# A change to a kernel

A Trainium2 kernel in raw Bass. Each change is traced through the code before it is run; then its result is given, and at the end why.

## The inputs

From the reference program:

~~~python
D_MODEL = 1024
BATCH = 1
SEQ = 256
DEPTH = 1
EPS = 1e-6
GDN_HEADS = 4
GDN_DK = 128
GDN_DV = 128
CONV_K = 4
CHUNK = 64
SWA_HEADS = 8
SWA_DH = 64
DILATED_BRANCHES = ((128, 1), (512, 4), (2048, 16))
SWA_BLOCK = 128
REL_BUCKETS = 32
REL_MAX_DIST = 2048
N_EXPERTS = 32
TOP_K = 4
D_FF = D_MODEL
SWIGLU_LIMIT = 7.0
SWIGLU_ALPHA = 1.702
MOE_BLOCK = 256
IN_WIDTHS = (GDN_HEADS * GDN_DK, GDN_HEADS * GDN_DK, GDN_HEADS * GDN_DV, GDN_HEADS * GDN_DV,
             GDN_HEADS, GDN_HEADS, SWA_HEADS * SWA_DH, SWA_HEADS * SWA_DH, SWA_HEADS * SWA_DH)
IN_DIM = sum(IN_WIDTHS)
CONV_DIM = 2 * GDN_HEADS * GDN_DK + GDN_HEADS * GDN_DV
MIX_WIDTH = GDN_HEADS * GDN_DV + SWA_HEADS * SWA_DH
kernel_name = 'hymba_gdn_dilated_swa_moe'
_drawn_inputs = setup_inputs
def setup_inputs(seed: int = 0) -> dict:
    key = jax.random.key(seed)
    ks = jax.random.split(key, 18)
    f32 = jnp.float32
    L = DEPTH
    nrm = jax.random.normal
    dt = jnp.exp(jax.random.uniform(ks[5], (L, GDN_HEADS), f32, math.log(1e-3), math.log(1e-1)))
    return {
        'x': nrm(ks[0], (BATCH, SEQ, D_MODEL), f32),
        'norm1_w': 1.0 + 0.05 * nrm(ks[1], (L, D_MODEL), f32),
        'w_in': nrm(ks[2], (L, D_MODEL, IN_DIM), f32) * D_MODEL ** -0.5,
        'conv_w': nrm(ks[3], (L, CONV_K, CONV_DIM), f32) * CONV_K ** -0.5,
        'a_log': jnp.log(jax.random.uniform(ks[4], (L, GDN_HEADS), f32, 1.0, 16.0)),
        'dt_bias': dt + jnp.log(-jnp.expm1(-dt)),
        'gdn_norm_w': 1.0 + 0.05 * nrm(ks[6], (L, GDN_DV), f32),
        'q_norm_w': 1.0 + 0.05 * nrm(ks[7], (L, SWA_DH), f32),
        'k_norm_w': 1.0 + 0.05 * nrm(ks[8], (L, SWA_DH), f32),
        'rel_bias': 0.5 * nrm(ks[9], (REL_BUCKETS, SWA_HEADS), f32),
        'w_out': nrm(ks[10], (L, MIX_WIDTH, D_MODEL), f32) * MIX_WIDTH ** -0.5,
        'norm2_w': 1.0 + 0.05 * nrm(ks[11], (L, D_MODEL), f32),
        'w_router': nrm(ks[12], (L, D_MODEL, N_EXPERTS), f32) * D_MODEL ** -0.5,
        'b_router': 0.01 * nrm(ks[13], (L, N_EXPERTS), f32),
        'w_gate_up': nrm(ks[14], (L, N_EXPERTS, D_MODEL, 2 * D_FF), f32) * D_MODEL ** -0.5,
        'b_gate_up': 0.01 * nrm(ks[15], (L, N_EXPERTS, 2 * D_FF), f32),
        'w_down': nrm(ks[16], (L, N_EXPERTS, D_FF, D_MODEL), f32) * D_FF ** -0.5,
        'b_down': 0.01 * nrm(ks[17], (L, N_EXPERTS, D_MODEL), f32),
    }
def setup_inputs(seed=0):
    import zlib
    import numpy as np
    out = dict(_drawn_inputs(seed))
    spreads = {}
    factors = {'k_norm_w': 4.171, 'b_gate_up': 8.0, 'b_down': 8.0}
    for name, (base, spread) in spreads.items():
        noise = np.random.default_rng([zlib.crc32(name.encode()), seed]).standard_normal(out[name].shape)
        drawn = base * np.exp(spread * noise) if base else spread * noise
        out[name] = __import__('jax').numpy.asarray(drawn.astype(out[name].dtype))
    for name, factor in factors.items():
        out[name] = (out[name] * factor).astype(out[name].dtype)
    return out
~~~

## The kernel

This version passes the check below. Parts that the changes do not touch are left out, as marked.

~~~python
import math
from contextlib import ExitStack
import concourse.bass as bass
import numpy as np
from concourse import mybir
ALU = mybir.AluOpType
ACT = mybir.ActivationFunctionType
AX_X = mybir.AxisListType.X
F32 = mybir.dt.float32
I32 = mybir.dt.int32
U32 = mybir.dt.uint32
P = 128
EPS = 1e-6
HG, DK = 4, 128
HS, DH = 8, 64
CONV_K = 4
BRANCHES = ((128, 1), (512, 4), (2048, 16))
REL_BUCKETS, REL_MAX_DIST = 32, 2048
N_EXP, TOP_K = 32, 4
LIMIT, ALPHA = 7.0, 1.702
FINE_BLOCKS = 10
LATE_BLOCKS, LAST_ORDER = 20, 24
END_PIECES = (0, 2, 4, 6, 7)
TABLE_BLOCK = 12
SLOTS = 64
MASKED = -1e30
FAR = 1e30
ABSENT = 1024.0
LOWEST = 3e38
# ... lines 30 to 42 left out
RING = [1, 0, *range(2, 12), "f0", "f1", "f2", "f3"]
LATE_UNITS = {12: 4, 13: 7, 14: 4}
def attention_order():
    text = ("z7 01 11 y8 02 z8 y9 12 z9 y10 13 03 14 z10 04 y11 05 n0 z11 06 f0 f1 15 f2 f3 y12 S0 z12 07 P0 S1 "
            "y13 z13 P1 08 T0 16 S2 09 O0 P2 17 T1 0A S3 O1 P3 0B y14 T2 0C 0M z14 1K s0 O2 S4 18 T3 P4 W0 O3 0N "
            "19 T4 0D 1A S5 O4 1B W1 P5 T5 X0 1C O5 1M X1 w0 1N W2 A0 H0 H1 1D R0 L0 W3 G0 M0 X2")
    names = {str(i): i for i in range(10)} | {"A": 10, "B": 11, "C": 12, "D": 13, "K": "K", "M": "M", "N": "N"}
    return [("gdn", int(w[0]), names[w[1]]) if w[0] in "01" else (w[0], int(w[1:]), None)
            for w in text.split()]
ORDER = attention_order()
PE_STAGES = {1, 2, 3, 4, 5, 6, 7, "K", 8, 9, 10, 11, 12, 13}
DVE_STAGES = PE_STAGES | {"M", "N"}
ACT_STAGES = {3, 4, 5, 7, 8, 9, "M", "N"}
# ... lines 56 to 59 left out
def stage_counts(stages):
    n, out = 0, {}
    for kind, t, s in ORDER:
        if kind == "gdn":
            n += s in stages
            out[t, s] = n
    return out
PE_DONE, DVE_DONE, ACT_DONE = (stage_counts(x) for x in (PE_STAGES, DVE_STAGES, ACT_STAGES))
GDN_SEQ = [(t, s) for kind, t, s in ORDER if kind == "gdn"]
def evacuated(user):
    return (RING + list(LATE_UNITS)).index(user) + 1
def z_bank(user):
    return LATE_UNITS[user] if user in LATE_UNITS else 5 + RING.index(user) % 3
class Tally:
    def __init__(self, eng, sem):
        self.eng, self.sem, self.n = eng, sem, 0
    def mark(self, ins):
        ins.then_inc(self.sem, 1)
        self.n += 1
    def step(self, ins):
        self.mark(ins)
        self.eng.wait_ge(self.sem, self.n)
def hybrid_layer(nc, x, norm1_w, w_in, conv_w, a_log, dt_bias, gdn_norm_w, q_norm_w, k_norm_w,
                 rel_bias, w_out, norm2_w, w_router, b_router, w_gate_up, b_gate_up, w_down,
                 b_down, dist_table, out):
    S, D = x.shape[1], x.shape[2]
    T = S // P
    KT = D // P
    C_GDN = 3 * HG * DK
    C_GATE, C_BA = C_GDN, C_GDN + HG * DK
    C_SWA = C_BA + 2 * HG
    MAXB = N_EXP + (S * TOP_K - N_EXP) // SLOTS + 1
    assert T == 2 and D == 1024 and w_in.shape[2] == C_SWA + 3 * HS * DH
    NB_MAX = MAXB - 1
    TW = S + P
    with ExitStack() as ctx:
        def sb(name, shape, dt=F32):
            return ctx.enter_context(nc.sbuf_tensor(name, shape, dt))
        def sem(name):
            return ctx.enter_context(nc.semaphore(name))
        SLOT = 2048
        ZPAD, ZSWA, MATS = 12 * (S + 4), 3 * T * 512, 6 * 512
        store = sb("store", [P, 4 * SLOT + ZPAD + ZSWA + MATS + 12 * SLOT])
        REST = 4 * SLOT + ZPAD + ZSWA + MATS
        END = REST + 8 * SLOT
        SIDE = END + 2 * SLOT
# ... lines 106 to 113 left out
        qkT = sb("qkT", [P, 2, HS // 2, S])
# ... lines 115 to 154 left out
        MAT = [dict(N=mats[:, 3 * t + 0], L=mats[:, 3 * t + 1], A=mats[:, 3 * t + 2],
                    D=zpm[:, 3 * t + 0], E=zpm[:, 3 * t + 1], F=zpm[:, 3 * t + 2],
                    G=a1m[:, 2 * t], H=a1m[:, 2 * t + 1], I=zswa[:, t], V=zswa[:, 2 + t])
# ... lines 158 to 164 left out
        pad, xgT, gt, up, sg, actT = (cv[:, m] for m in range(6))
# ... lines 166 to 171 left out
        SGT = qk[:, 1, 0:S]
        SEL = [qk[:, 1, S:S + P], rows_sel[:]]
        chosen = SEL
        oh_cur = qk[:, 1, S + T * SLOTS:S + T * SLOTS + SLOTS]
        SG = qk[:, 2, 0:T * 2 * SLOTS].rearrange("p (t s) -> p t s", t=T)
        RM = qk[:, 2, 256:256 + T * MAXB].rearrange("p (t b) -> p t b", t=T)
        GB = qk[:, 2, 256 + T * MAXB:256 + 2 * T * MAXB].rearrange("p (t b) -> p t b", t=T)
# ... lines 179 to 199 left out
        bank = [ctx.enter_context(nc.psum_tensor(f"bank{i}", [P, 512], F32)) for i in range(8)]
        swa_s = [bank[5], bank[6]]
        fd_dram = nc.dram_tensor("bias_by_distance", [HS, P, TW], F32, kind="Internal").ap()
# ... lines 203 to 225 left out
        l2_sq, l2_psum, l2_root, l2_done = sem("l2_sq"), sem("l2_psum"), sem("l2_root"), sem("l2_done")
        gdn_psum, gdn_dve, gdn_act = sem("gdn_psum"), sem("gdn_dve"), sem("gdn_act")
        s_psum, s_max, p_exp, p_ready, pt_psum, pt_ready, o_psum, o_ready = (
            sem(n) for n in ("s_psum", "s_max", "p_exp", "p_ready", "pt_psum", "pt_ready", "o_psum", "o_ready"))
        h_psum, h_ready, h_sq, h_rstd, hn_ready, hT_psum, hT_left, hT_right = (
            sem(n) for n in ("h_psum", "h_ready", "h_sq", "h_rstd", "hn_ready", "hT_psum", "hT_left", "hT_right"))
        lg_psum, lg_max, lg_exp, mask_ready, gates_ready, gT_psum, gT_ready = (
            sem(n) for n in ("lg_psum", "lg_max", "lg_exp", "mask_ready", "gates_ready", "gT_psum", "gT_ready"))
        cnt_psum, nb_ready, end_psum, rank_psum, rt_psum, rt_ready, tab_psum, tab_ready = (
            sem(n) for n in ("cnt_psum", "nb_ready", "end_psum", "rank_psum", "rt_psum", "rt_ready", "tab_psum",
                             "tab_ready"))
        w_used = sem("w_used")
        wgu_used, wdn_used = sem("wgu_used"), sem("wdn_used")
        g_min, sig_ready, act_ready, actT_psum, actT_ready = (
            sem(n) for n in ("g_min", "sig_ready", "act_ready", "actT_psum", "actT_ready"))
        nbl_psum, rmT_ready, gT_made = sem("nbl_psum"), sem("rmT_ready"), sem("gT_made")
        S_ready, SG_ready, oh_ready, SGT_psum, SGT_ready = (
            sem(n) for n in ("S_ready", "SG_ready", "oh_ready", "SGT_psum", "SGT_ready"))
        first_ready = sem("first_ready")
        xgT_psum, xgT_ready, y_ready, acc_done, out_ready = (
            sem(n) for n in ("xgT_psum", "xgT_ready", "y_ready", "acc_done", "out_ready"))
        counts_ready, off_psum, win_ready, pad_ready, chosen_ready, ch_psum, held, xs_ready = (
            sem(n) for n in ("counts_ready", "off_psum", "win_ready", "pad_ready", "chosen_ready", "ch_psum",
                             "held", "xs_ready"))
        up_step, out_left, out_right, st_right = (sem(n) for n in ("up_step", "out_left", "out_right", "st_right"))
        block = ctx.enter_context(nc.Block())
        win = w_in[0].rearrange("(k p) n -> p k n", p=P)
        PIECES = [512, 0, 1024, C_SWA, C_SWA + 512, C_SWA + 1024, C_GATE]
        CONV_AT = {1: 4, 2: 6, 3: 0, 4: 2, 5: 8, 6: 10}
        H_BANK, TURN_BANK, FIRST_BANK = [1, 0, 5, 6], [1, 0, 2, 3], [6, 2]
        L2_SQ = [sc[:, 0], sc[:, 1], a1m[:, 2], a1m[:, 3]]
        L2_BANK = [2, 3, 0, 1]
        def slot_at(slot, odd=0):
            if slot < 4:
                return slot * SLOT + odd * 4 * SLOT
            if slot < 8:
                return REST + (slot - 4) * SLOT + odd * 8 * SLOT
            return REST + (slot - 4) * SLOT
        def piece(j):
            at = slot_at(2 * (j % 4))
            return store[:, at:at + 2 * SLOT].rearrange("p (k n) -> p k n", n=512)
        def heads(ap, h=HG):
            return ap.rearrange("p (h n) -> p h n", h=h)
        def wide(cols, n):
            return cols.unsqueeze(2).to_broadcast([cols.shape[0], cols.shape[1], n])
        def each_head(mask):
            return mask.unsqueeze(1).to_broadcast([P, HG, P])
        def h_rows(t, k):
            return hn[:, t, k * P:(k + 1) * P]
        def expert_tile(e_ap, tile):
            if tile < 4:
                half, m = divmod(tile, 2)
                src = w_gate_up[0][e_ap, half * 4 * P:(half + 1) * 4 * P, :]
                return src.rearrange("a (p m i) n -> p m (a i n)", p=P, m=2)[:, m]
            half = tile - 4
            src = w_down[0][e_ap, half * 4 * P:(half + 1) * 4 * P, :]
            return src.rearrange("a (p c) n -> p (a c n)", p=P)
        def tile_dst(tile, odd=0):
            return store[:, bass.ds(slot_at(2 * tile, odd), 2 * SLOT)]
        def expert_half(e_ap, half):
            src = w_gate_up[0][e_ap, half * 4 * P:(half + 1) * 4 * P, :]
            return src.rearrange("a (p i) n -> p (a i n)", p=P)
        def half_dst(half, odd):
            return store[:, bass.ds(slot_at(4 * half, odd), 4 * SLOT)]
        side = tile_dst(3, 1)
        @block.sync
        def _(sp):
            sp.dma_start(hx[:, 0, :], x[0, 0:P, :]).then_inc(ld_x[0], 16)
            sp.dma_start(hx[:, 1, :], x[0, P:2 * P, :]).then_inc(ld_x[1], 16)
            c0 = PIECES[0]
            sp.dma_start(piece(0)[:, 0:4], win[:, 0:4, c0:c0 + 512]).then_inc(ld_first, 16)
            sp.dma_start(piece(0)[:, 4:], win[:, 4:, c0:c0 + 512]).then_inc(ld_win[0], 16)
            sp.dma_start(dtab, dist_table).then_inc(ld_rel, 16)
            sp.dma_start(cw_rows, conv_w[0].rearrange("i (c p) -> (i c) p", p=P)).then_inc(ld_rel, 16)
            for j, c0 in enumerate(PIECES):
                if j == 0:
                    continue
                if j >= 4:
                    sp.wait_ge(z_psum, 2 * (j - 4) + 3)
                sp.dma_start(piece(j), win[:, :, c0:c0 + 512]).then_inc(ld_win[j % 4], 16)
                if j == 3:
                    sp.wait_ge(dist_ready, 1)
# ... lines 308 to 331 left out
            for c in range(2):
                rows = slice(2 * N_EXP + N_EXP * c, 3 * N_EXP + N_EXP * c)
                sp.dma_start(bdn[rows, :], b_down[0][:, c * 512:(c + 1) * 512]).then_inc(ld_moe, 16)
            sp.wait_ge(pt_psum, 6)
            sp.wait_ge(gdn_dve, DVE_DONE[1, "N"])
# ... lines 337 to 344 left out
            def expert_of(b):
                return sp.value_load(nbl[0:1, bass.ds(b, 1)], min_val=0, max_val=N_EXP - 1)
            def load_down(m, e, off):
                for hf in range(2):
                    sp.wait_ge(wdn_used, 2 * m + (2 * off + hf - 1))
                    sp.dma_start(tile_dst(4 + hf), expert_tile(bass.ds(e, 1), 4 + hf)).then_inc(ld_tile[4 + hf], 16)
            def load_rows(m):
                for i in range(4):
                    sp.wait_ge(wgu_used, 4 * m + i - 3)
                    sp.wait_ge(ld_tile[i], 16 * m + 16)
                    sp.dma_start(tile_dst(i, (m + 1) % 2), expert_tile(slice(m + 1, m + 2), i)).then_inc(ld_tile[i], 16)
# ... lines 356 to 369 left out
            def load_block(m, e, e_next, down_at, whole, off=0, tiled=None):
                odd = sp.value_load(parity[0:1, bass.ds(m + (off + 1), 1)], min_val=0, max_val=1)
                for half in range(2):
# ... lines 373 to 380 left out
                    for i in (2 * half, 2 * half + 1):
                        sp.wait_ge(wgu_used, 4 * m + (4 * off + i - 3))
                        sp.wait_ge(ld_tile[i], 16 * tiled if tiled and i % 2 else 16 * m + (16 * off + 16))
                        sp.dma_start(tile_dst(i, odd), expert_tile(bass.ds(e_next, 1), i)).then_inc(ld_tile[i], 16)
                if down_at == 2:
                    load_down(m, e, off)
# ... lines 387 to 410 left out
            for i, f in enumerate(END_PIECES):
                half, last = f // 4, (END_PIECES + (KT,))[i + 1] - f
                c = slice(f % 4 * D, (f % 4 + last) * D)
                sp.dma_start(dst[half][:, c], src[half][:, c]).then_inc(ld_end[i], 16)
            for t in range(T):
                sp.wait_ge(out_left, t + 1)
# ... lines 417 to 468 left out
        def _(act):
# ... lines 470 to 492 left out
            for dst, src in small:
                act.dma_start(dst, src).then_inc(ld_small, 16)
            z = Tally(act, z_evac)
            def evac(u):
                act.wait_ge(z_psum, {1: 1, 0: 2}.get(u, u + 1))
                src = bank[z_bank(u)]
                if u == 0:
# ... lines 500 to 508 left out
            def flip(u):
                a, t = divmod(u, T)
                act.wait_ge(qkT_psum, u + 1)
                act.wait_ge(dec_dve, 2)
                z.mark(act.activation(qkT[:, a, :, t * P:(t + 1) * P],
                                      heads(bank[z_bank(f"f{u}")][:]), ACT.Copy,
                                      scale=col[:, 17 + a:18 + a]))
            si = Tally(act, silu_ready)
            def silu(u):
                act.wait_ge(conv_ready, u)
                v = conv[:, CONV_AT[u]:CONV_AT[u] + 2, :]
                si.mark(act.activation(v, v, ACT.Silu))
            l2q = Tally(act, l2_sq)
            def square(u):
                act.wait_ge(silu_ready, si.n)
                v = conv[:, CONV_AT[u]:CONV_AT[u] + 2, :].rearrange("p c s -> p (c s)")
                l2q.mark(act.activation(L2_SQ[u - 1], v, ACT.Square))
            da = Tally(act, dec_act)
            er = Tally(act, e_ready)
            def decays(t):
                act.wait_ge(gap_ready, 2 + t)
                er.mark(act.activation(MAT[t]["N"], MAT[t]["N"], ACT.Exp, scale=-1.0))
                er.mark(act.activation(MAT[t]["L"], MAT[t]["L"], ACT.Exp, scale=-1.0))
                er.mark(act.activation(MAT[t]["A"], MAT[t]["A"], ACT.Exp))
# ... lines 533 to 572 left out
            gs, hs, hl, hnr, le = (Tally(act, q) for q in (gsilu, h_sq, hT_left, hn_ready, lg_exp))
            def square_half(t, hf):
                act.wait_ge(h_ready, 2 * t + hf + 1)
                c = slice(hf * 512, (hf + 1) * 512)
                st.step(act.activation(hn[:, t, c], hx[:, t, c], ACT.Square,
                                       accum_out=nrm[:, 0, 2 * t + hf:2 * t + hf + 1]))
            def h_left(t):
                act.wait_ge(hT_psum, 2 * t + 1)
                if t:
                    act.wait_ge(lg_psum, t)
                hl.mark(act.copy(hnT[:, 0:4], heads(bank[TURN_BANK[2 * t]][:])))
            def h_sums(t):
                square_half(t, 0)
                st.step(act.activation(nrm[:, 0, 4 + t:5 + t], nrm[:, 0, 2 * t:2 * t + 1], ACT.Identity,
                                       bias=col[:, 0:1], scale=1.0 / D))
                h_left(t)
                square_half(t, 1)
                hs.mark(act.activation(nrm[:, 1, t:t + 1], nrm[:, 0, 2 * t + 1:2 * t + 2], ACT.Sqrt,
                                       bias=nrm[:, 0, 4 + t:5 + t], scale=1.0 / D))
            def h_normed(t):
                act.wait_ge(h_rstd, t + 1)
                hnr.mark(act.activation(hn[:, t, :].rearrange("q (h i p) -> q h i p", h=2, i=4),
                                        hx[:, t, :].rearrange("q (h p i) -> q h i p", h=2, i=4), ACT.Copy,
                                        scale=nrm[:, 1, 2 + t:3 + t]))
            def exps(t):
                act.wait_ge(lg_max, t + 1)
                le.mark(act.activation(ex[t], lg[t][:, 0:N_EXP], ACT.Exp, bias=nrm[:, 7, t:t + 1]))
            def fetch_table(func):
                st.step(act.activation(nrm[:, 0, 8:9], col[:, 2:3], func))
# ... lines 602 to 650 left out
            def gated(b):
                act.wait_ge(g_min, b + 1)
                act.activation(sg, gt, ACT.Sigmoid, scale=ALPHA).then_inc(sig_ready, 1)
            def evacuate(b):
                act.wait_ge(SGT_psum, b + 1)
                act.copy(SGT, bank[7][:, 0:S]).then_inc(SGT_ready, 1)
            def window(b):
                at8 = act.value_load(win_at[0:1, bass.ds(b, 1)], min_val=0, max_val=KT * S * TOP_K)
                act.wait_ge(wgu_used, 4 * b)
                act.copy(xgT.rearrange("p (i h s) -> p i h s", i=4, h=2),
                         flow[:, bass.ds(at8, KT * SLOTS)].rearrange("p (s h i) -> p i h s", h=2, i=4)
                         ).then_inc(xgT_ready, 1)
            def output(b, src, dst=yb):
                act.wait_ge(wdn_used, 2 * b + 2)
                act.copy(dst, src[:]).then_inc(y_ready, 1)
            def expert_block(b):
                gated(b)
                evacuate(b)
                window(b + 1)
                output(b, bank[7])
# ... lines 671 to 703 left out
            gated(two_less + 1)
            act.wait_ge(SGT_psum, two_less + 2)
            act.copy(SGT_last, bank[6][:, 0:S]).then_inc(SGT_ready, 1)
            output(two_less, bank[7])
# ... lines 708 to 714 left out
        def _(dve):
# ... lines 716 to 719 left out
            def rstd_diag(t):
                dve.wait_ge(x_sq, t + 1)
                st.step(dve.reciprocal(nrm[:, 1, 2 + t:3 + t], nrm[:, 1, t:t + 1]))
                dg.mark(dve.tensor_scalar(diag[t], ident[:], nrm[:, 1, 2 + t:3 + t], None, ALU.mult))
            xt = Tally(dve, xnT_ready)
            def turned_x(i):
                t, q = divmod(i, 2)
                dve.wait_ge(xT_psum, i + 1)
                xt.mark(dve.tensor_tensor(xnT[:, 4 * q:4 * q + 4, t * P:(t + 1) * P], heads(bank[i][:]),
                                          wide(w12[:, 4 * q:4 * q + 4], P), ALU.mult))
# ... lines 730 to 815 left out
            def h_add(t):
                for hf in range(2):
                    dve.wait_ge(h_psum, 2 * t + hf + 1)
                    v = hx[:, t, hf * 512:(hf + 1) * 512]
                    hr.mark(dve.tensor_tensor(v, bank[H_BANK[2 * t + hf]][:], v, ALU.add))
            def h_right(t):
                dve.wait_ge(hT_psum, 2 * t + 2)
                hrt.mark(dve.tensor_copy(hnT[:, 4:8], heads(bank[TURN_BANK[2 * t + 1]][:])))
# ... lines 824 to 836 left out
            def place(t):
                dve.wait_ge(rank_psum, t + 1)
                st.step(dve.scalar_tensor_tensor(out=rm[t], in0=bank[7][:, 32 * t:32 * t + N_EXP], scalar=ABSENT,
                                                 in1=gone[t], op0=ALU.add, op1=ALU.add))
                sr.mark(dve.tensor_tensor(SEL[t].rearrange("p (b s) -> p b s", b=2),
                                          iota_p[:, 0:SLOTS].unsqueeze(1).to_broadcast([P, 2, SLOTS]),
                                          wide(rm[t][:, 0:2], SLOTS), ALU.is_equal))
            def shares(t):
                dve.wait_ge(lg_exp, t + 1)
                st.step(dve.tensor_tensor(share[t], ex[t], mask[t], ALU.mult))
                st.step(dve.reduce_sum(nrm[:, 7, 2 + t:3 + t], share[t], AX_X))
                st.step(dve.reciprocal(nrm[:, 7, 4 + t:5 + t], nrm[:, 7, 2 + t:3 + t]))
                st.step(dve.tensor_scalar(gates[t], share[t], nrm[:, 7, 4 + t:5 + t], None, ALU.mult))
            n_exp = 0
            for kind, a, s in ORDER:
# ... lines 852 to 888 left out
                if kind == "gdn":
                    t, m = a, MAT[a]
                    X, Y, Z = bank[2 * t], bank[2 * t + 1], bank[4]
# ... lines 892 to 915 left out
                        st.step(dve.tensor_tensor(heads(m["I"]), heads(Y[:]), wide(gd[:, 10, t], P), ALU.mult))
# ... lines 917 to 924 left out
                            st.mark(dve.tensor_tensor(heads(m["I"]), heads(Y[:]), wide(gd[:, 8, t], P), ALU.mult))
# ... lines 926 to 982 left out
            st.step(dve.reduce_sum(oh4[:, 0:N_EXP], ident[:].rearrange("p (c f) -> p f c", c=4), AX_X))
            dve.tensor_copy(oh_cur, oh4[:, 0:1].to_broadcast([P, SLOTS])).then_inc(oh_ready, 1)
            st.mark(dve.memset(minus_one, -1.0))
            h_add(1)
# ... lines 987 to 990 left out
            def turned_rows(b, half):
                dve.wait_ge(xgT_psum, half + 1)
                fr[half].mark(dve.tensor_tensor((xgT_second if b else xgT).rearrange("p (i h s) -> p i h s", i=4, h=2)[:, :, half],
                                                heads(bank[FIRST_BANK[half]][:])[:, :, SLOTS * b:SLOTS * (b + 1)],
                                                wide(w2p[:, 4 * half:4 * half + 4], SLOTS), ALU.mult))
# ... lines 996 to 999 left out
            def counts():
                for half in range(2):
                    turned_rows(1, half)
                dve.wait_ge(cnt_psum, 1)
                st.step(dve.tensor_copy(cnt, bank[3][0:N_EXP, 0:1]))
                st.step(dve.tensor_scalar(within, ones[0:N_EXP, :], cnt, float(SLOTS), ALU.mult, ALU.min))
                Tally(dve, counts_ready).mark(dve.scalar_tensor_tensor(out=beyond, in0=ones[0:N_EXP, :], scalar=cnt,
                                                                       in1=within, op0=ALU.mult, op1=ALU.subtract))
            def both(f):
                st.mark(f(0))
                st.step(f(1))
# ... lines 1011 to 1024 left out
            cr = Tally(dve, chosen_ready)
            def choose(chunk):
                if chunk:
                    st.step(dve.tensor_scalar(pos4, pos4, -float(P), None, ALU.add))
                both(lambda t: dve.tensor_scalar(chosen[t], iota_p[:], pos4[:, 4 * t:4 * t + 1], None, ALU.is_equal))
                for k in range(1, TOP_K):
                    for t in range(T):
                        ins = dve.scalar_tensor_tensor(out=chosen[t], in0=iota_p[:],
                                                       scalar=pos4[:, 4 * t + k:4 * t + k + 1], in1=chosen[t],
                                                       op0=ALU.is_equal, op1=ALU.add)
                        if k == TOP_K - 1:
                            cr.mark(ins)
                        elif t:
                            st.step(ins)
                        else:
                            st.mark(ins)
            def first_chunk():
                counts()
                positions()
                choose(0)
            xs = Tally(dve, xs_ready)
            hold, hd = (up, sg), Tally(dve, held)
            def sorted_half(chunk, half):
                at = KT * P * chunk
                return flow[:, at:at + KT * P].rearrange("p (s k) -> p k s", k=KT)[:, 4 * half:4 * half + 4]
            def sorted_rows(chunk):
                for half in range(2):
                    dve.wait_ge(ch_psum, 16 if chunk == 7 else 2 * chunk + half + 1)
                    src, w2 = heads(bank[6 - half][:]), wide(w2p[:, 4 * half:4 * half + 4], P)
                    if chunk == 6:
                        hd.mark(dve.tensor_tensor(heads(hold[half]), src, w2, ALU.mult))
                    else:
                        xs.mark(dve.tensor_tensor(sorted_half(chunk, half), src, w2, ALU.mult))
            def expert_block(b, last=False, chunk=None, beside=None, turned=bank[4]):
                if chunk is not None:
                    choose(chunk)
                for t in range(T):
                    ins = dve.tensor_scalar(SG[:, t, :].rearrange("p (a s) -> p a s", a=2),
                                            iota_p[:, 0:SLOTS].unsqueeze(1).to_broadcast([P, 2, SLOTS]),
                                            RM[:, t, bass.ds(b, 1)], GB[:, t, bass.ds(b, 1)],
                                            ALU.is_equal, ALU.mult)
                ins.then_inc(SG_ready, 1)
                if beside is not None:
                    beside()
                dve.wait_ge(wgu_used, 4 * b + 4)
                dve.tensor_scalar(gt, bank[4][:], LIMIT, None, ALU.min).then_inc(g_min, 1)
                dve.tensor_scalar(up, bank[5][:], LIMIT, -LIMIT, ALU.min, ALU.max).then_inc(up_step, 1)
                dve.wait_ge(up_step, 2 * b + 1)
                dve.wait_ge(g_min, b + 1)
                dve.scalar_tensor_tensor(out=up, in0=up, scalar=1.0, in1=gt, op0=ALU.add,
                                         op1=ALU.mult).then_inc(up_step, 1)
                if not last:
                    dve.tensor_copy(oh_cur, oh4[:, bass.ds(b + 1, 1)].to_broadcast([P, SLOTS])
                                    ).then_inc(oh_ready, 1)
                dve.wait_ge(up_step, 2 * b + 2)
                dve.wait_ge(sig_ready, b + 1)
                dve.tensor_tensor(gt.rearrange("q (c r) -> q r c", c=4), up.rearrange("q (r c) -> q r c", c=4),
                                  sg.rearrange("q (r c) -> q r c", c=4), ALU.mult).then_inc(act_ready, 1)
                dve.wait_ge(actT_psum, b + 1)
                dve.tensor_copy(actT_last if last else actT, turned[:]).then_inc(actT_ready, 1)
                if chunk is not None:
                    sorted_rows(chunk)
            expert_block(0, beside=first_chunk)
            sorted_rows(0)
            for b in range(1, FINE_BLOCKS):
                expert_block(b, chunk={1: 1, 3: 2, 5: 3, 7: 4, 8: 5, 9: 6}.get(b))
            choose(7)
            sorted_rows(7)
            dve.wait_ge(held, 2)
            for half in range(2):
                xs.mark(dve.tensor_copy(sorted_half(6, half), heads(hold[half])))
            dve.wait_ge(xs_ready, 16)
            with dve.Fori(FINE_BLOCKS, TABLE_BLOCK) as b:
                expert_block(b)
            g4 = Tally(dve, gates_ready)
            for t in range(T):
                g4.mark(dve.tensor_copy(gates4[t].rearrange("p (c e) -> p c e", c=4),
                                        gates[t].unsqueeze(1).to_broadcast([P, 4, N_EXP])))
            nb = Tally(dve, nb_ready)
            st.step(dve.tensor_scalar(more, cnt, float(SLOTS), None, ALU.is_gt))
            for j in range(2, S // SLOTS):
                ins = dve.scalar_tensor_tensor(out=more, in0=cnt, scalar=float(j * SLOTS), in1=more,
                                               op0=ALU.is_gt, op1=ALU.add)
                (st.step if j < S // SLOTS - 1 else nb.mark)(ins)
            def later_tables():
                dve.wait_ge(end_psum, 1)
                tr = Tally(dve, tab_ready)
                st.mark(dve.tensor_scalar(extra_at, bank[6][0:N_EXP, 443:444], -float(SLOTS), None, ALU.add))
                st.step(dve.tensor_scalar(col[0:N_EXP, 25:27], bank[6][0:N_EXP, 440:442], float(N_EXP), None, ALU.add))
                st.step(dve.tensor_scalar(oh, iota_b[:], beg, None, ALU.is_ge))
                st.step(dve.scalar_tensor_tensor(out=oh, in0=iota_b[:], scalar=end, in1=oh, op0=ALU.is_lt,
                                                 op1=ALU.mult))
                st.step(dve.tensor_scalar(since, iota_b[:], beg, 1.0, ALU.subtract, ALU.add))
                tr.mark(dve.tensor_scalar(nbl[0:1, MAXB:MAXB + 1], bank[6][0:1, 442:443], float(N_EXP), None, ALU.add))
                rt = Tally(dve, rt_ready)
# ... lines 1120 to 1147 left out
        def _(pe):
# ... lines 1149 to 1165 left out
            def ring_bank(user):
                i = RING.index(user)
                if i >= 3:
                    pe.wait_ge(z_evac, i - 2)
                return bank[z_bank(user)]
            def take_shared(step):
                for users, first in ((BANK4, None), (BANK7, ("z", "f2", None))):
                    if step not in users:
                        continue
                    i = users.index(step)
                    kind, a, s = (users[i - 1] if i else first) or ("", 0, None)
                    if kind == "z":
                        pe.wait_ge(z_evac, evacuated(a))
                    elif kind == "gdn":
                        pe.wait_ge(gdn_dve, DVE_DONE[a, s])
                    elif kind:
                        pe.wait_ge(pt_ready if kind == "T" else o_ready, a + 1)
# ... lines 1183 to 1243 left out
            def l2_sum(u):
                if u >= 2:
                    pe.wait_ge(gap_ready, u)
                pe.wait_ge(l2_sq, u + 1)
                l2.mark(mm(bank[L2_BANK[u]][:], ones[:], L2_SQ[u], start=True, stop=True))
# ... lines 1249 to 1263 left out
            def project(i, ks):
                t, hf = divmod(i, 2)
                for k in ks:
                    lhsT = mix_gdn[:, k] if k < HG else mix_swa[:, k - HG]
                    last = mm(bank[H_BANK[i]][:], lhsT[:, t * P:(t + 1) * P],
                              wout[:, k, hf * 512:(hf + 1) * 512], start=k == HG, stop=k == HG - 1)
                return last
            def add_residual(t, hf):
                mm(bank[2 * t + hf][:], ident[:], hx[:, t, 512 * hf:512 * (hf + 1)], start=True, stop=False,
                   skip_group_check=True)
            def add_mixture(t):
                pe.wait_ge(gT_ready, t + 1)
                for hf in range(2):
                    rows = slice(2 * N_EXP + N_EXP * hf, 3 * N_EXP + N_EXP * hf)
                    mm(bank[2 * t + hf][:], gT[t][rows, :], bdn[rows, :], start=False, stop=False,
                       skip_group_check=True)
            ht, lp, rk = (Tally(pe, q) for q in (hT_psum, lg_psum, rank_psum))
            def turn(i):
                t, q = divmod(i, 2)
                pe.wait_ge(h_ready, i + 1)
                for k in range(4):
                    c = (4 * q + k) * P
                    ins = tp(bank[TURN_BANK[i]][:, k * P:(k + 1) * P], hx[:, t, c:c + P], ident[:])
                ht.mark(ins)
            def logits(t, half):
                if half == 0:
                    pe.wait_ge(wr_ready, 1)
                    if t:
                        pe.wait_ge(S_ready, t)
                pe.wait_ge(hT_right if half else hT_left, t + 1)
                for k in range(4 * half, 4 * half + 4):
                    ins = mm(bank[4][:, 32 * t:32 * t + N_EXP], hnT[:, k], wr[:, k, :],
                             start=k == 0, stop=k == KT - 1)
                if half:
                    lp.mark(ins)
            def ranks(t):
                pe.wait_ge(mask_ready, t + 1)
                ins = mm(bank[7][:, 32 * t:32 * t + N_EXP], ustr[:], mask[t], start=t == 0, stop=True,
                         skip_group_check=True)
                if t == 0:
                    ins = mm(bank[7][:, 32:64], ones[:], mask[0], start=False, stop=False, skip_group_check=True)
                rk.mark(ins)
            def gather(t, ks=range(KT)):
                for k in ks:
                    c = (k % 4) * P
                    ins = mm(bank[FIRST_BANK[k // 4]][:, c:c + P], h_rows(t, k), SEL[t],
                             start=t == 0 and k % 4 == 0, stop=t == T - 1, skip_group_check=True)
                return ins
            for kind, a, s in ORDER:
# ... lines 1313 to 1360 left out
                if kind == "gdn":
                    t, m = a, MAT[a]
                    X, Y, Z = bank[2 * t], bank[2 * t + 1], bank[4]
# ... lines 1364 to 1371 left out
                    take_shared((kind, t, s))
                    def product(dst, lhsT, rhs, start=True, stop=True):
                        for h in range(HG):
                            c = slice(h * P, (h + 1) * P)
                            last = mm(dst[:, c], lhsT(h) if callable(lhsT) else lhsT[:, c],
                                      rhs(h) if callable(rhs) else rhs[:, c], start=start, stop=stop)
                        return last
                    def flip(dst, src):
                        for h in range(HG):
                            c = slice(h * P, (h + 1) * P)
                            last = tp(dst[:, c], src(h) if callable(src) else src[:, c], ident[:])
                        return last
# ... lines 1384 to 1487 left out
            def offsets():
                before = ustr[0:N_EXP, 0:N_EXP]
                pe.wait_ge(first_ready, 2)
                pe.wait_ge(xgT_ready, 2)
                pe.wait_ge(counts_ready, 1)
                mm(bank[6][:, 96:96 + 2 * N_EXP], within, ustr[0:N_EXP, 0:2 * N_EXP], start=True, stop=False,
                   skip_group_check=True)
                Tally(pe, off_psum).mark(mm(bank[6][:, 128:128 + N_EXP], beyond, before, start=False, stop=True,
                                            skip_group_check=True))
            def chunk_half(c, half):
                if half == 0:
                    pe.wait_ge(chosen_ready, T * c + T)
                if isinstance(c, int) and c == 7:
                    pe.wait_ge(held, half + 1)
                elif not isinstance(c, int) or c:
                    pe.wait_ge(xs_ready, 2 * c + (half - 1))
                for i in range(4):
                    for t in range(T):
                        ins = mm(bank[6 - half][:, i * P:(i + 1) * P], h_rows(t, 4 * half + i), chosen[t],
                                 start=t == 0, stop=t == T - 1)
                ins.then_inc(ch_psum, 1)
            def combine(final=False, ts=range(T)):
                turned, y = (SGT_last, yb_last) if final else (SGT, yb)
                for t in ts:
                    for hf in range(2):
                        last = mm(bank[2 * t + hf][:], turned[SLOTS * hf:SLOTS * (hf + 1), t * P:(t + 1) * P],
                                  y[SLOTS * hf:SLOTS * (hf + 1), :], start=False, stop=False,
                                  skip_group_check=True)
                        if final:
                            last.then_inc(acc_done, 1)
            def turn_tables():
                pe.wait_ge(gates_ready, T)
                for t in range(T):
                    ins = tp(bank[6][:, t * P:(t + 1) * P], gates4[t], ident[:])
                Tally(pe, gT_psum).mark(ins)
                for t in range(T):
                    ins = tp(bank[6][0:N_EXP, S + t * P:S + (t + 1) * P], rm[t], ident[:])
                Tally(pe, rt_psum).mark(ins)
            def later_blocks():
                pe.wait_ge(nb_ready, 1)
                pe.wait_ge(gT_ready, T)
                pe.wait_ge(rmT_ready, 1)
                mm(bank[6][0:N_EXP, 440:441], ucum[0:N_EXP, 0:N_EXP], more, start=True, stop=True)
                mm(bank[6][0:N_EXP, 441:442], ustr[0:N_EXP, 0:N_EXP], more, start=True, stop=True)
                mm(bank[6][0:N_EXP, 443:444], ustr[0:N_EXP, 0:N_EXP], beyond[:, 0:1], start=True, stop=False)
                mm(bank[6][0:N_EXP, 443:444], ones[0:N_EXP, 0:N_EXP], within[:, 0:1], start=False, stop=True)
                Tally(pe, end_psum).mark(mm(bank[6][0:1, 442:443], ones[0:N_EXP, 0:1], more, start=True, stop=True))
            def block_rows():
                pe.wait_ge(rt_ready, 1)
                pe.wait_ge(tab_ready, 5)
                mm(bank[6][0:1, 320:320 + MAXB], col[0:N_EXP, 8:9], oh, start=True, stop=True)
                mm(bank[6][0:1, 384:384 + MAXB], extra_at, oh, start=True, stop=False)
                Tally(pe, nbl_psum).mark(mm(bank[6][0:1, 384:384 + MAXB], minus_one, ohr, start=False, stop=True))
            def block_tables():
                pe.wait_ge(tab_ready, 7)
                for t in range(T):
                    c = slice(t * MAXB, (t + 1) * MAXB)
                    mm(bank[6][:, c], rmT[:, t], oh, start=True, stop=False)
                    mm(bank[6][:, c], ones[0:N_EXP, :], ohr, start=False, stop=True)
                    mm(bank[6][:, 128 + t * MAXB:128 + (t + 1) * MAXB], gT[t][0:N_EXP, :], oh,
                       start=True, stop=True)
                ins = mm(bank[6][:, 256:256 + MAXB], rep4[:], oh, start=True, stop=True)
                Tally(pe, tab_psum).mark(ins)
            def gate_up(b, odd, whole=False, tiled=None, beside={}):
                early = isinstance(b, int) and b < 2
                rows = xgT_second if early and b else xgT
                if early and not b:
                    pe.wait_ge(ld_moe, 16 * 6)
                pe.wait_ge(oh_ready, b + 1)
                order = [(bank[4], 0, 0), (bank[4], 1, 512), (bank[5], 0, 1024), (bank[5], 1, 1536)]
                for c, (dst, hf, c0) in enumerate(order):
                    mm(dst[SLOTS * hf:SLOTS * (hf + 1), :], oh_cur[N_EXP * c:N_EXP * (c + 1), :],
                       bgu[N_EXP * c:N_EXP * (c + 1), :], start=True, stop=False)
                for k in range(KT):
                    if k % 4 == 0:
                        pe.wait_ge(ld_tile[k // 2], 16 * (b + 1))
                    elif k % 4 == 2 and not whole:
                        pe.wait_ge(ld_tile[k // 2], 16 * tiled if tiled else 16 * (b + 1))
                    if k == 6 and isinstance(b, int) and b == 1:
                        pe.wait_ge(ld_side, 16)
                    if early and k == 0:
                        pe.wait_ge(first_ready, b + 1)
                    elif k == (4 if early else 0):
                        pe.wait_ge(xgT_ready, b + 1)
                    c = (k % 4) * P + (k // 4) * SLOTS
                    for dst, hf, c0 in order:
                        ins = mm(dst[SLOTS * hf:SLOTS * (hf + 1), :], rows[:, c:c + SLOTS],
                                 store[:, slot_at(k, odd) + c0:slot_at(k, odd) + c0 + 512], start=False, stop=k == KT - 1)
                    if k % 2:
                        ins.then_inc(wgu_used, 1)
                    if k in beside:
                        beside[k]()
            def turn_gates(b, dst=bank[7]):
                pe.wait_ge(SG_ready, b + 1)
                for t in range(T):
                    ins = tp(dst[:, t * P:(t + 1) * P], SG[:, t, :], ident[:])
                ins.then_inc(SGT_psum, 1)
            def turn_act(b, dst=bank[4]):
                pe.wait_ge(act_ready, b + 1)
                for c in range(4):
                    ins = tp(dst[:, c * P:(c + 1) * P], gt[:, c * P:(c + 1) * P], ident[:])
                ins.then_inc(actT_psum, 1)
            def turns(b, chunk=None):
                turn_gates(b)
                if chunk is not None:
                    chunk_half(chunk, 0)
                turn_act(b)
                if chunk is not None:
                    chunk_half(chunk, 1)
                pe.wait_ge(actT_ready, b + 1)
                pe.wait_ge(SGT_ready, b + 1)
            def down(b, half, last_at=None):
                last = last_at is not None
                dst, turned = (bank[5], actT_last) if last else (bank[7], actT)
                at = last_at if last else slot_at(8)
                early = isinstance(b, int) and b < 2
                apart = isinstance(b, int) and (b, half) in ((1, 0), (2, 1))
                if apart:
                    pe.wait_ge(ld_extra, 16 * (b + 1))
                elif not last:
                    pe.wait_ge(ld_tile[4 + half], 16 * (b + 1) if early else 16 * b)
                for f in range(4 * half, 4 * half + 4):
                    if last and f in END_PIECES:
                        pe.wait_ge(ld_end[END_PIECES.index(f)], 16)
                    w = store[:, at + f * D:at + (f + 1) * D]
                    if apart:
                        w = extra[:, (f - 4 * half) * D:(f - 4 * half + 1) * D]
                    c = (f % 4) * P + (f // 4) * SLOTS
                    for hf in range(2):
                        ins = mm(dst[SLOTS * hf:SLOTS * (hf + 1), :], turned[:, c:c + SLOTS],
                                 w[:, hf * 512:(hf + 1) * 512], start=f == 0, stop=f == KT - 1)
                ins.then_inc(wdn_used, 1)
            def rest(b, chunk=None):
                turns(b, chunk)
                down(b, 0)
                if isinstance(chunk, int) and chunk == 6:
                    chunk = 7
                    chunk_half(chunk, 0)
                    chunk_half(chunk, 1)
                down(b, 1)
                if chunk is not None:
                    pe.wait_ge(xs_ready, 14 if isinstance(chunk, int) and chunk == 7 else 2 * chunk + 2)
            def expert_block(b, odd, chunk=None):
                gate_up(b, odd)
                pe.wait_ge(y_ready, b)
                combine()
                rest(b, chunk)
            def later_block(b, odd, tiled=None):
                gate_up(b, odd, whole=tiled is None, tiled=tiled)
                pe.wait_ge(y_ready, b)
                combine()
                rest(b)
            def table_block(b, odd):
                turn_tables()
                gate_up(b, odd, whole=True, beside={1: later_blocks, 3: block_rows, 5: block_tables})
                pe.wait_ge(y_ready, b)
                combine()
                for t in range(T):
                    add_mixture(t)
                rest(b)
            def last_two(b, odd):
                gate_up(b, odd, tiled=FINE_BLOCKS + 2)
                pe.wait_ge(y_ready, b)
                combine()
                turn_gates(b)
                turn_act(b, bank[6])
                gate_up(b + 1, 1 - odd, tiled=FINE_BLOCKS + 3)
                pe.wait_ge(actT_ready, b + 1)
                pe.wait_ge(SGT_ready, b + 1)
                down(b, 0)
                turn_gates(b + 1, bank[6])
                turn_act(b + 1)
                down(b, 1)
                pe.wait_ge(actT_ready, b + 2)
                down(b + 1, 0, last_at=slot_at(0, odd))
                down(b + 1, 1, last_at=slot_at(0, odd))
                pe.wait_ge(y_ready, b + 1)
                combine(ts=(0,))
                pe.wait_ge(SGT_ready, b + 2)
                pe.wait_ge(y_ready, b + 2)
                combine(final=True, ts=(0,))
                combine(ts=(1,))
                combine(final=True, ts=(1,))
            gate_up(0, 0, beside={3: offsets})
            for hf in range(2):
                add_residual(1, hf)
            rest(0, 0)
            expert_block(1, 1, 1)
# ... lines 1676 to 1701 left out
_INS = ["x", "norm1_w", "w_in", "conv_w", "a_log", "dt_bias", "gdn_norm_w", "q_norm_w", "k_norm_w", "rel_bias",
        "w_out", "norm2_w", "w_router", "b_router", "w_gate_up", "b_gate_up", "w_down", "b_down"]
def kernel(**inputs):
# ... lines 1705 to 1710 left out
    for name in _INS + ["dist_table"]:
# ... lines 1712 to 1714 left out
        args.append(nc.dram_tensor(f"in_{name}_dram", a.shape, _mybir.dt.from_np(a.dtype), kind="ExternalInput").ap())
    shape = inputs["x"].shape
    args.append(nc.dram_tensor("out_dram", shape, _mybir.dt.float32, kind="ExternalOutput").ap())
# ... lines 1718 to 1721 left out
~~~

## The check

Each version is built for the chip and then run in the instruction-level simulator with its race detector on. The run must end, and the outputs must be finite and agree with the reference within bounds. A version can fail by a data race, a semaphore race, a deadlock, NaN or inf, wrong values, a read of memory that it has not written, or a refusal by the build. The simulator fills memory that was never written with NaN and refuses most reads of bytes that still belong to an earlier tile. The race detector takes semaphore waits and drains, with what follows from them, as order. Queue order serves between TensorE's matmuls and transposes, except in the row-tile case below; on another engine it does not order a compute instruction's write after an earlier compute instruction's read, whatever the distance. It also counts as data races, when nothing orders them, two engines on one PSUM bank and 32-partition quadrant, reads included; two matmuls from different row tiles of one tiling mode into one bank and quadrant; and two Pool instructions in which different Q7 cores both read or both write the same 16 partitions, the cores being counted from each operand's start partition. A wait on an engine's compute instruction covers its earlier compute instructions. Most reads of SBUF or PSUM bytes last written under another tensor's name are refused, padding included.

## Change 1, to the kernel above

~~~diff
--- before.py
+++ after.py
@@ -241,7 +241,7 @@
         nbl_psum, rmT_ready, gT_made = sem("nbl_psum"), sem("rmT_ready"), sem("gT_made")
         S_ready, SG_ready, oh_ready, SGT_psum, SGT_ready = (
             sem(n) for n in ("S_ready", "SG_ready", "oh_ready", "SGT_psum", "SGT_ready"))
-        first_ready = sem("first_ready")
+        first_ready, gate_psum = sem("first_ready"), sem("gate_psum")
         xgT_psum, xgT_ready, y_ready, acc_done, out_ready = (
             sem(n) for n in ("xgT_psum", "xgT_ready", "y_ready", "acc_done", "out_ready"))
         counts_ready, off_psum, win_ready, pad_ready, chosen_ready, ch_psum, held, xs_ready = (
@@ -1058,6 +1058,8 @@
             def expert_block(b, last=False, chunk=None, beside=None, turned=bank[4]):
                 if chunk is not None:
                     choose(chunk)
+                if not isinstance(b, int) or b:
+                    dve.wait_ge(SGT_psum, b)
                 for t in range(T):
                     ins = dve.tensor_scalar(SG[:, t, :].rearrange("p (a s) -> p a s", a=2),
                                             iota_p[:, 0:SLOTS].unsqueeze(1).to_broadcast([P, 2, SLOTS]),
@@ -1066,20 +1068,21 @@
                 ins.then_inc(SG_ready, 1)
                 if beside is not None:
                     beside()
+                dve.wait_ge(gate_psum, b + 1)
+                dve.tensor_scalar(gt, bank[4][:], LIMIT, None, ALU.min).then_inc(g_min, 1)
+                dve.wait_ge(g_min, b + 1)
+                dve.wait_ge(sig_ready, b + 1)
+                dve.tensor_tensor(sg, gt, sg, ALU.mult).then_inc(up_step, 1)
                 dve.wait_ge(wgu_used, 4 * b + 4)
-                dve.tensor_scalar(gt, bank[4][:], LIMIT, None, ALU.min).then_inc(g_min, 1)
                 dve.tensor_scalar(up, bank[5][:], LIMIT, -LIMIT, ALU.min, ALU.max).then_inc(up_step, 1)
-                dve.wait_ge(up_step, 2 * b + 1)
-                dve.wait_ge(g_min, b + 1)
-                dve.scalar_tensor_tensor(out=up, in0=up, scalar=1.0, in1=gt, op0=ALU.add,
-                                         op1=ALU.mult).then_inc(up_step, 1)
+                dve.wait_ge(up_step, 2 * b + 2)
+                dve.scalar_tensor_tensor(out=gt.rearrange("q (c r) -> q r c", c=4),
+                                         in0=up.rearrange("q (r c) -> q r c", c=4), scalar=1.0,
+                                         in1=sg.rearrange("q (r c) -> q r c", c=4), op0=ALU.add,
+                                         op1=ALU.mult).then_inc(act_ready, 1)
                 if not last:
                     dve.tensor_copy(oh_cur, oh4[:, bass.ds(b + 1, 1)].to_broadcast([P, SLOTS])
                                     ).then_inc(oh_ready, 1)
-                dve.wait_ge(up_step, 2 * b + 2)
-                dve.wait_ge(sig_ready, b + 1)
-                dve.tensor_tensor(gt.rearrange("q (c r) -> q r c", c=4), up.rearrange("q (r c) -> q r c", c=4),
-                                  sg.rearrange("q (r c) -> q r c", c=4), ALU.mult).then_inc(act_ready, 1)
                 dve.wait_ge(actT_psum, b + 1)
                 dve.tensor_copy(actT_last if last else actT, turned[:]).then_inc(actT_ready, 1)
                 if chunk is not None:
@@ -1569,10 +1572,15 @@
                         pe.wait_ge(first_ready, b + 1)
                     elif k == (4 if early else 0):
                         pe.wait_ge(xgT_ready, b + 1)
-                    c = (k % 4) * P + (k // 4) * SLOTS
-                    for dst, hf, c0 in order:
-                        ins = mm(dst[SLOTS * hf:SLOTS * (hf + 1), :], rows[:, c:c + SLOTS],
-                                 store[:, slot_at(k, odd) + c0:slot_at(k, odd) + c0 + 512], start=False, stop=k == KT - 1)
+                    parts = {KT - 2: (), KT - 1: [(j, q) for q in (order[:2], order[2:]) for j in (k - 1, k)]}
+                    for j, quarters in parts.get(k, [(k, order)]):
+                        c = (j % 4) * P + (j // 4) * SLOTS
+                        for dst, hf, c0 in quarters:
+                            ins = mm(dst[SLOTS * hf:SLOTS * (hf + 1), :], rows[:, c:c + SLOTS],
+                                     store[:, slot_at(j, odd) + c0:slot_at(j, odd) + c0 + 512], start=False,
+                                     stop=j == KT - 1)
+                        if j == KT - 1 and quarters[0][0] is bank[4]:
+                            ins.then_inc(gate_psum, 1)
                     if k % 2:
                         ins.then_inc(wgu_used, 1)
                     if k in beside:
@@ -1588,12 +1596,11 @@
                     ins = tp(dst[:, c * P:(c + 1) * P], gt[:, c * P:(c + 1) * P], ident[:])
                 ins.then_inc(actT_psum, 1)
             def turns(b, chunk=None):
-                turn_gates(b)
+                turn_act(b)
                 if chunk is not None:
                     chunk_half(chunk, 0)
-                turn_act(b)
-                if chunk is not None:
                     chunk_half(chunk, 1)
+                turn_gates(b)
                 pe.wait_ge(actT_ready, b + 1)
                 pe.wait_ge(SGT_ready, b + 1)
             def down(b, half, last_at=None):
@@ -1649,8 +1656,8 @@
                 gate_up(b, odd, tiled=FINE_BLOCKS + 2)
                 pe.wait_ge(y_ready, b)
                 combine()
+                turn_act(b, bank[6])
                 turn_gates(b)
-                turn_act(b, bank[6])
                 gate_up(b + 1, 1 - odd, tiled=FINE_BLOCKS + 3)
                 pe.wait_ge(actT_ready, b + 1)
                 pe.wait_ge(SGT_ready, b + 1)
~~~

### Trace

**Step 1. The hunks.**
- Semaphores: `gate_psum` is added beside `first_ready`.
- DVE `expert_block`, top: a wait `SGT_psum >= b` now stands before the writes of `SG`, unless b is the integer 0.
- DVE `expert_block`, body: `gt` is read out of `bank[4]` after `gate_psum >= b + 1`. `sg` becomes gt*sg, `up` comes from `bank[5]` after `wgu_used`, and one `scalar_tensor_tensor` writes `gt`. `up_step` still gets two increments per block, and the `oh_cur` copy moves after `act_ready`.
- PE `gate_up`: k = 6 issues nothing. k = 7 issues slots 6 and 7 into `bank[4]`, then 6 and 7 into `bank[5]`.
- PE `turns`: the order becomes `turn_act`, both chunk halves, `turn_gates`.
- PE `last_two`: `turn_act(b, bank[6])` precedes `turn_gates(b)`.

**Step 2. Does the regrouped matmul order compute the same sums?** `parts[6]` is `()`, so k = 6 makes no matmul, but its waits still run: `ld_tile[3]`, and `ld_side` when b is 1. At k = 7 the list is (6, bank4 quarters), (7, bank4), (6, bank5), (7, bank5). Each uses c = (j % 4)*128 + 64, giving 320 for j = 6 and 448 for j = 7, the old columns. `slot_at(j, odd)` follows j. Start is False for all, since the bias matmul opened each group, and `stop=j == KT - 1` closes each quarter once. All eight slots reach all four quarters.

**Step 3. Are the increments on the right instructions?** At j = 7 with bank4 quarters, `ins` is the hf = 1 matmul, the last into `bank[4]`. It receives `gate_psum`. Matmuls complete in program order, as the Trainium skill says on its TensorE page, so hf = 0 is covered. `wgu_used` goes on the last bank5 matmul, a different instruction. The count stays four per block (k = 1, 3, 5, 7). Tile 2 (slots 4, 5) is still released at k = 5, and tile 3 after every use of slots 6 and 7. `beside` keys are 1, 3 and 5, untouched by the empty k = 6.

**Step 4. Can DVE read `bank[4]` while PE writes it?** After `gate_psum` PE writes `bank[5]`, then `combine` writes banks 0 to 3 (`add_mixture` too). The next writer of `bank[4]` is `turn_act`, behind `act_ready >= b + 1`, or in `last_two` the bias of `gate_up(b + 1)`, behind `oh_ready >= b + 2`. The `oh_cur` copy is issued after DVE has waited for `g_min` and `up_step >= 2b + 2`, so both PSUM reads are over. `oh_cur` itself was read at the start of `gate_up(b)`, and `wgu_used >= 4b + 4` covers that.

**Step 5. Are the elementwise hazards covered?** Block 0: g_min reaches 1, ACT computes sigmoid into `sg`, and sig_ready reaches 1. DVE waits for both, then writes `sg`; up_step is 1. `up` is written; up_step is 2. The wait is `2 * b + 2` = 2, so both results are complete before the last instruction reads them. That instruction overwrites `gt`, whose readers were ACT (waited through `sig_ready`) and the product (waited through `up_step`).
Block 5: up_step was 10, becomes 11 and 12, and the wait is 12.
Across blocks, `gt`, `up` and `sg` were last read by DVE's own final instruction and by `turn_act`. `actT_psum >= b + 1` follows `act_ready` and covers them before block b + 1 writes, and ACT's next sigmoid waits for the new `g_min`. The value is (up + 1)*gt*sigmoid, the old product in another association.

**Step 6. Is `SG` overwritten before `turn_gates` reads it?** The late `turn_gates` makes `actT_psum` useless for this. The added `dve.wait_ge(SGT_psum, b)` replaces it: block 1 needs 1, block 10 in the `Fori` needs 10, and each `turn_gates` adds one. Block 0 has no earlier reader. `SG_ready` still precedes the transpose.

**Step 7. Does that wait close a cycle?** `turn_gates(b - 1)` needs SG_ready b, already posted, and what stands before it in `turns`. For chunk c, half 0 needs `chosen_ready` 2c + 2, from `choose` at the top of the same DVE block (chunk 0: from `first_chunk`, before the `gate_psum` wait), and xs_ready 2c - 1. Half 1 needs 2c. Both belong to chunk c - 1, which DVE finished in an earlier block.
Block 0: DVE's `first_chunk` needs `off_psum`, sent by `offsets` at k = 3, before `gate_psum`. PE's `offsets` needs `counts_ready`, sent inside the same callback.
Block 9, chunk 6: PE issues both halves, turns the gates, runs `down(9, 0)`, then chunk 7. DVE meanwhile holds the halves and runs `choose(7)`; its `ch_psum >= 16` comes before block 10's `SGT_psum` wait. `down(9, 0)` needs SGT_ready 10, and ACT can give it after `turn_gates(9)`. No cycle forms.

**Step 8. Do the moved chunk halves collide with PSUM readers?** Half 0 writes `bank[6]`, half 1 writes `bank[5]`. `bank[5]` was read for `up`, covered by `act_ready` in the preceding `turn_act`. DVE then copies `bank[4]` into `actT`, a bank PE leaves alone. `sorted_rows` reads `bank[6]` while PE writes `bank[5]` or `bank[7]`. `bank[5]` is reused by the next `gate_up` after the unchanged `xs_ready` wait in `rest`.

**Step 9. `bank[7]` and `SGT`.** `turn_gates(b)` writes `bank[7]`, last read by ACT's `output(b - 1)`; `y_ready >= b` precedes `combine`. ACT rewrites `SGT` after `SGT_psum >= b + 1`, later than the `combine` that reads it. `down` waits for `SGT_ready` before using `bank[7]`.

**Step 10. The tail.** `turn_act(b, bank[6])` waits for `act_ready >= b + 1`, which follows SG_ready on DVE, so moving it forward loses no DVE order. `turn_gates(b)` comes before `gate_up(b + 1)`, so DVE's next `SGT_psum` wait is met. `turn_gates(b + 1, bank[6])` follows `actT_ready >= b + 1`, when DVE has emptied `bank[6]`. `turn_act(b + 1)` writes `bank[4]` after act_ready b + 2. ACT's `gated(two_less + 1)` needs the g_min that `gate_psum` allows.

**Step 11. The table block.** `nb_ready` is still sent before the table block, and `beside` still runs before the `gate_psum` wait on DVE, so `later_blocks` and its companions at k = 1, 3, 5 get `nb_ready` and `tab_ready` as before. Parts of `later_tables` and the DVE and ACT tails are left out. The printed lines show no dependence there on the old order of `turn_gates`.

**Step 12. Legality.** The new product reads two SBUF tensors over the same partitions. The final instruction uses the 3-D patterns that the removed one used, with an immediate scalar. `gate_psum` has one producer and one waiter. The counter waits accept a loop register, as `pe.wait_ge(y_ready, b)` does.

**Step 13. Weighing.** No fault was found. The riskiest new access is the next block's write of `SG` against the late `turn_gates` read, closed by `dve.wait_ge(SGT_psum, b)`. Next is the early read of `bank[4]`, closed by `ins.then_inc(gate_psum, 1)` on its last matmul. The remaining doubt lies in left-out ACT and DVE lines. The forecast is a pass.

Verdict before the run: it passes the check (chance of passing: 90 in 100).

### Result

The version passed the check.

## Why change 1 passed

A near version failed with a data race:

~~~text
RaceCondition: Single-core race (core 0)
WRITE(qkT) without proper synchronization with prior op READ(qkT) which is PE instruction #636, but this WRITE is only synchronized with PE instructions through #635.
Prior Instruction I-3544 :  PE Matmult wait:S[SG_ready]>=1 out=[dt.float32@bank7_set:[[512, 128], [1, 128]]] in=[dt.float32@ident_set:[[128, 128], [1, 128]], dt.float32@qkT_set+1024:[[2048, 128], [1, 128]]] start_tensor_calc=True stop_tensor_calc=True is_transpose=True tile_size=(128, 128) tile_position=(0, 0) 
[cut]
~~~

From that version to this one:

~~~diff
--- before.py
+++ after.py
@@ -1059,4 +1059,6 @@
                 if chunk is not None:
                     choose(chunk)
+                if not isinstance(b, int) or b:
+                    dve.wait_ge(SGT_psum, b)
                 for t in range(T):
                     ins = dve.tensor_scalar(SG[:, t, :].rearrange("p (a s) -> p a s", a=2),
~~~

The place most easily broken is `SG`. DVE rewrites it at the top of every `expert_block`, while PE reads it in `turn_gates`. In the old order `turn_gates(b)` stood before `turn_act(b)`, so DVE's `dve.wait_ge(actT_psum, b + 1)` also covered the `SG` transposes. A wait on an engine's compute instruction covers its earlier compute instructions; that rule comes from the check's text. The new `turns` puts `turn_gates(b)` after `turn_act(b)` and after both chunk halves, and `last_two` swaps the pair too. `actT_psum` therefore no longer covers them. The added `dve.wait_ge(SGT_psum, b)` does, because `SGT_psum` is raised by the last transpose of `turn_gates`.

The near version lacks only this wait. Its message names a WRITE to `qkT` against PE #636, a read at `qkT_set+1024` into `bank7` with `wait:S[SG_ready]>=1`. That is the first transpose of `turn_gates(0)`. The write is likely block 1's `SG`. Its cover ends at #635, likely the last matmul of `chunk_half(0, 1)`, which `sorted_rows(0)` waits for through `ch_psum`. #636 is the next PE instruction.

The early read of `bank[4]` is kept right by `ins.then_inc(gate_psum, 1)` on the last matmul into that bank, with `act_ready` or `oh_ready` ahead of the next writer.

On a chip. No chip run of this version is shown, and a pass in the simulator leaves that open.

The trace in hindsight. The forecast was right. Step 6 decided it, and step 13 named the very access that the near run reports.

Step 5 is false in "Across blocks, `gt`, `up` and `sg` were last read by DVE's own final instruction and by `turn_act`". After block 9, `up` and `sg` hold chunk 6 through `hold`, and are last read by the copies into `sorted_half(6, half)`. `dve.wait_ge(xs_ready, 16)` covers those reads before block 10.

Step 2 is false in "its waits still run: `ld_tile[3]`" for `table_block` and for each `later_block` without `tiled`: there `whole` is True and skips that wait.

Step 11 rested on left-out lines. The pass settles its doubt about the table block and the tails for the simulator only.

To carry over. When a PE read is moved behind the instruction whose semaphore used to cover it, find the next write of that buffer and check that its engine waits, directly or through another engine, on a semaphore raised by the moved read, by a later PE compute instruction, or by PE at or after an explicit drain that follows the read.
